# A change to a kernel

A Trainium2 kernel in Tile. Each change is traced through the code before it is run; then its result is given, and at the end why.

## The inputs

From the reference program:

~~~python
D_MODEL = 1024
BATCH = 1
SEQ = 1024
DEPTH = 1
DEC_BATCH = 1
DEC_SEQ = 1024
PAST_LEN = 128
D_MIX = D_MODEL
MLA_HEADS = 4
NOPE_DIM = 128
ROPE_DIM = 64
V_DIM = 128
QK_DIM = NOPE_DIM + ROPE_DIM
Q_LORA = 256
KV_LORA = 128
ROPE_THETA = 10000.0
Q_BLOCK = 128
MLA_WIDTH = MLA_HEADS * V_DIM
FOURIER_WIDTH = D_MIX - MLA_WIDTH
F_GROUPS = 8
F_GROUP_DIM = FOURIER_WIDTH // F_GROUPS
D_IN = Q_LORA + KV_LORA + ROPE_DIM + FOURIER_WIDTH
D_FF = int(math.ceil(8 * D_MODEL / 3 / 256) * 256)
N_MOD = 6
EPS = 1e-6
kernel_name = "hybrid_mla_fnet_adaln_encoder"
_drawn_inputs = setup_inputs
def setup_inputs(seed: int = 0) -> dict:
    key = jax.random.key(seed)
    ks = jax.random.split(key, 24)
    f32 = jnp.float32
    def nrm(k, shape, fan_in, mult=1.0):
        return jax.random.normal(k, shape, f32) * (mult * fan_in ** -0.5)
    def gain(k, shape):
        return 1.0 + 0.05 * jax.random.normal(k, shape, f32)
    return {
        "x_prompt": jax.random.normal(ks[0], (BATCH, SEQ, D_MODEL), f32),
        "x_sample": jax.random.normal(ks[1], (DEC_BATCH, DEC_SEQ, D_MODEL), f32),
        "c_prompt": jax.random.normal(ks[2], (BATCH, D_MODEL), f32),
        "c_sample": jax.random.normal(ks[3], (DEC_BATCH, D_MODEL), f32),
        "w_ada": nrm(ks[4], (DEPTH, D_MODEL, N_MOD * D_MODEL), D_MODEL, 0.5),
        "b_ada": 0.02 * jax.random.normal(ks[5], (DEPTH, N_MOD * D_MODEL), f32),
        "g_mix": gain(ks[6], (DEPTH, D_MODEL)),
        "w_in": nrm(ks[7], (DEPTH, D_MODEL, D_IN), D_MODEL),
        "g_q_lat": gain(ks[8], (DEPTH, Q_LORA)),
        "w_uq": nrm(ks[9], (DEPTH, Q_LORA, MLA_HEADS * QK_DIM), Q_LORA),
        "g_kv_lat": gain(ks[10], (DEPTH, KV_LORA)),
        "w_ukv": nrm(ks[11], (DEPTH, KV_LORA, MLA_HEADS * (NOPE_DIM + V_DIM)), KV_LORA),
        "w_four": nrm(ks[12], (DEPTH, F_GROUPS, F_GROUP_DIM, F_GROUP_DIM), F_GROUP_DIM),
        "w_out": nrm(ks[13], (DEPTH, D_MIX, D_MODEL), D_MIX),
        "g_ffn": gain(ks[14], (DEPTH, D_MODEL)),
        "w_gate": nrm(ks[15], (DEPTH, D_MODEL, D_FF), D_MODEL),
        "w_up": nrm(ks[16], (DEPTH, D_MODEL, D_FF), D_MODEL),
        "w_down": nrm(ks[17], (DEPTH, D_FF, D_MODEL), D_FF),
        "g_final": gain(ks[18], (D_MODEL,)),
    }
def setup_inputs(seed=0):
    import zlib
    import numpy as np
    out = dict(_drawn_inputs(seed))
    spreads = {}
    factors = {'b_ada': 2.799,
     'g_mix': 6.41,
     'g_q_lat': 8.0,
     'w_uq': 3.144,
     'g_kv_lat': 8.0,
     'g_ffn': 3.898}
    for name, (base, spread) in spreads.items():
        noise = np.random.default_rng([zlib.crc32(name.encode()), seed]).standard_normal(out[name].shape)
        drawn = base * np.exp(spread * noise) if base else spread * noise
        out[name] = __import__('jax').numpy.asarray(drawn.astype(out[name].dtype))
    for name, factor in factors.items():
        out[name] = (out[name] * factor).astype(out[name].dtype)
    return out
~~~

## The kernel

This version passes the check below. Parts that the changes do not touch are left out, as marked.

~~~python
import functools
import math
from contextlib import ExitStack
import numpy as np
import concourse.bass as bass
import concourse.tile as tile
from concourse import mybir
from concourse.masks import make_identity
from concourse._compat import with_exitstack
F32 = mybir.dt.float32
F32R = mybir.dt.float32r
BF16 = mybir.dt.bfloat16
# ... lines 13 to 17 left out
P = 128
D = 1024
N = 1024
NC = D // P
HEADS = 4
NOPE = 128
ROPE = 64
VD = 128
QL = 256
KVL = 128
# ... lines 28 to 34 stand in the diff
EPS = 1e-6
SCALE = 1.0 / math.sqrt(NOPE + ROPE)
NCOS = 256
NNYQ = 24
NZC = NCOS + NNYQ
NZS = 256
NCS = NZC + NZS
NTE = 258
NT = 514
@with_exitstack
def hybrid_encoder_kernel(ctx: ExitStack, tc: tile.TileContext, a: dict):
    nc = tc.nc
    here = {}
    def rd(t):
        return t.bitcast(F32)
    def split(hi, lo, src):
        here["a"] = nc.scalar.copy(hi, src).ins
        here["v"] = nc.vector.tensor_tensor(out=lo, in0=src, in1=rd(hi), op=ALU.subtract).ins
    def behind():
        st = ExitStack()
        st.enter_context(tc.issue_after(here["a"]))
        st.enter_context(tc.issue_after(here["v"]))
# ... lines 57 to 61 left out
    const = ctx.enter_context(tc.tile_pool(name="const", bufs=1))
    tiny = ctx.enter_context(tc.tile_pool(name="tiny", bufs=4))
    dram = ctx.enter_context(tc.tile_pool(name="dram", bufs=1, space=DRAM))
    ident = const.tile([P, P], F32, name="ident")
    make_identity(nc, ident)
    identr = const.tile([P, P], F32R, name="identr")
    nc.vector.tensor_copy(identr, ident)
# ... lines 69 to 72 left out
    def rstd(ms, n):
        v = tiny.tile([P, 2], F32, name="rs_v")[:, :n]
        y = tiny.tile([P, 2], F32, name="rs_y")[:, :n]
        w = tiny.tile([P, 2], F32, name="rs_w")[:, :n]
        r = tiny.tile([P, 2], F32, name="rs_r")[:, :n]
        nc.gpsimd.tensor_scalar(out=v, in0=ms, scalar1=EPS, scalar2=None, op0=ALU.add)
        nc.gpsimd.tensor_tensor(out=y, in0=v, in1=mhalf[:, :n], op=ALU.pow)
        nc.gpsimd.tensor_tensor(out=w, in0=y, in1=y, op=ALU.mult)
        nc.gpsimd.tensor_tensor(out=w, in0=w, in1=v, op=ALU.mult)
        nc.gpsimd.tensor_scalar(out=w, in0=w, scalar1=-0.5, scalar2=1.5, op0=ALU.mult, op1=ALU.add)
        here["p"] = nc.gpsimd.tensor_tensor(out=r, in0=w, in1=y, op=ALU.mult).ins
        return r
    s1 = [const.tile([P, NC], F32, name=f"s1_{s}") for s in range(2)]
    sh1 = [const.tile([P, NC], F32, name=f"sh1_{s}") for s in range(2)]
    s2 = [const.tile([P, NC], F32, name=f"s2_{s}") for s in range(2)]
    sh2 = [const.tile([P, NC], F32, name=f"sh2_{s}") for s in range(2)]
# ... lines 89 to 91 left out
    wo_d = dram.tile([P, 4, D], F32, name="wo_d")
    wm_d = [dram.tile([P, 4, D], F32, name=f"wm_d{s}") for s in range(2)]
    wn_d = [dram.tile([NNYQ, D], F32, name=f"wn_d{s}") for s in range(2)]
# ... lines 95 to 97 left out
    fo_d = [dram.tile([N, D], F32, name=f"fo_d{s}") for s in range(2)]
    x2_d = [dram.tile([N, D], F32, name=f"x2_d{s}") for s in range(2)]
    s_d = [dram.tile([7, NF // 2, P, 512], F32, name=f"s_d{s}") for s in range(2)]
    t_d = dram.tile([4, NF // 2, P, 512], F32, name="t_d")
    h2_d = [dram.tile([P, NC, N], F32, name=f"h2_d{s}") for s in range(2)]
    xs = [a["x0"], a["x1"]]
# ... lines 104 to 106 left out
    def add(out, x, y, eng):
        eng.tensor_tensor(out=out, in0=x, in1=y, op=ALU.add)
    def rows(j, u):
        return slice(512 * u + P * j, 512 * u + P * j + P)
    def mod_vecs(mr, bank, bT, gT, bcol, gi, sv, shv):
        pt = bank().rearrange("p (a b) -> p a b", a=4)
        for c in range(4):
            nc.tensor.transpose(pt[:, c, :], mr[:, c * P : (c + 1) * P], ident)
        for s in range(2):
            for j in range(2):
                nc.vector.tensor_tensor(
                    out=shv[s][:, 4 * j : 4 * j + 4], in0=pt[:, :, 32 * j + s],
                    in1=bT[:, bcol + 4 * j : bcol + 4 * j + 4], op=ALU.add)
                nc.vector.tensor_tensor(
                    out=sv[s][:, 4 * j : 4 * j + 4], in0=pt[:, :, 64 + 32 * j + s],
                    in1=bT[:, bcol + 8 + 4 * j : bcol + 12 + 4 * j], op=ALU.add)
            nc.vector.tensor_scalar(out=sv[s], in0=sv[s], scalar1=1.0, scalar2=None, op0=ALU.add)
            nc.vector.tensor_tensor(out=sv[s], in0=sv[s], in1=gT[:, gi, :], op=ALU.mult)
# ... lines 125 to 129 left out
    with ExitStack() as st:
# ... lines 131 to 134 left out
        def bank():
            return pp.tile([P, 512], F32, tag="b", name="bank")
        def xtile():
            return w2.tile([P, D], F32, tag="x", name="xt", bufs=4)
        def stile(name):
            return w.tile([P, 512], F32, tag="sk", name=name, bufs=3)
        wuqT = w.tile([P, HEADS, QL], F32, tag="hh0", name="wuqT")
# ... lines 142 to 168 left out
        def mod_mm(key, c, wt):
            if c == 0:
                mods[key] = bank()
# ... lines 172 to 174 left out
        def mod_row(key):
            mr = stile("modrow")
            nc.vector.tensor_copy(mr, mods.pop(key))
            return mr
        def fold_loads():
            wukT = w.tile([P, HEADS, KVL], F32, tag="lh", name="wukT", bufs=2)
            nc.sync.dma_start(wukT, a["wukT"])
            nc.sync.dma_start(wuqT, a["wuqT"])
            gkvr = w.tile([P, KVL], F32, tag="t1", name="gkvr", bufs=2)
# ... lines 184 to 187 left out
        def fold_q(wukT, gkvr, gq):
            for h in range(HEADS):
                ps = bank().rearrange("p (a b) -> p a b", a=4)
                for c in range(2):
                    nc.tensor.matmul(ps[:, c, :], wuqT[:, h, c * P : (c + 1) * P], wukT[:, h, :], start=True, stop=True)
                    nc.vector.scalar_tensor_tensor(
                        out=wq[:, c, h * P : (h + 1) * P], in0=ps[:, c, :], scalar=gq[:, c : c + 1], in1=gkvr,
                        op0=ALU.mult, op1=ALU.mult)
# ... lines 196 to 198 left out
        def fold_out(h, wo2, wuvT, gq):
            for g in range(2):
                gs = slice(512 * g, 512 * g + 512)
                ps = bank()
                nc.tensor.matmul(ps, wuvT[:, h, :], wo2[:, h % 2, gs], start=True, stop=True)
                so = stile("so")
                nc.vector.tensor_scalar(out=so, in0=ps, scalar1=gq[:, 2:3], scalar2=None, op0=ALU.mult)
                (nc.gpsimd if h < 2 else nc.sync).dma_start(wo_d[:, h, gs], so)
        def fold_pe(wpe, gq):
            for c in range(2):
                nc.vector.tensor_scalar(
                    out=wq[:, c, 512:768], in0=wpe[:, c, :], scalar1=gq[:, c : c + 1], scalar2=None, op0=ALU.mult)
            nc.gpsimd.dma_start(wq_d, wq)
        def small_weights():
            w4 = w.tile([P, 4, 2, GD], F32, tag="gah0", name="w4")
            nc.sync.dma_start(w4, a["w4"])
            for b in range(2):
                pr = slice(64 * b, 64 * b + 64)
# ... lines 217 to 223 left out
        def extras():
# ... lines 225 to 233 left out
            for c in range(NC):
                if c + 1 < NC:
                    nxt = mod_load(c + 1, cols1, wada_tile())
# ... lines 237 to 298 left out
        def norm(k):
            s, j = pairs[k]
            ms = tiny.tile([P, 2], F32, name="ms")
            xt = []
            for u in range(2):
                t = xtile()
                nc.sync.dma_start(t, xs[s][rows(j, u), :])
                jk = w.tile([P, D], BF16, tag="junk", name="junk", bufs=1)
                nc.scalar.activation(jk, t, AF.Square, scale=1.0 / 32.0, accum_out=ms[:, u : u + 1])
                xt.append(t)
            r = rstd(ms, 2)
            for u in range(2):
                nc.vector.tensor_scalar(out=xt[u], in0=xt[u], scalar1=r[:, u : u + 1], scalar2=None, op0=ALU.mult)
            st1["x", k] = xt
        def flip(k, g):
            s, j = pairs[k]
            if g == 0:
                st1["hf", k] = w2.tile([P, NC, 2, P], F32, tag="hf", name="hf", bufs=1)
                st1["hh", k] = w.tile([P, NC, 2, P], F32R, tag=f"hh{k % 2}", name="hh")
                st1["hl", k] = w.tile([P, NC, 2, P], F32R, tag=f"hl{k % 2}", name="hl")
            hf, xt = st1["hf", k], st1["x", k]
            pt = bank().rearrange("p (c u t) -> p c u t", c=2, u=2)
            for c in range(2):
                for u in range(2):
                    cc = 2 * g + c
                    nc.tensor.transpose(pt[:, c, u, :], xt[u][:, cc * P : (cc + 1) * P], ident)
            for c in range(2):
                cc = 2 * g + c
                nc.scalar.activation(hf[:, cc], pt[:, c], AF.Identity, bias=sh1[s][:, cc : cc + 1], scale=s1[s][:, cc : cc + 1])
            gs = slice(2 * g, 2 * g + 2)
            split(st1["hh", k][:, gs], st1["hl", k][:, gs], hf[:, gs])
        def evenodd(k):
            hf = st1.pop(("hf", k))
            eo = []
            for i, op in enumerate((ALU.add, ALU.subtract)):
# ... lines 334 to 336 left out
                for g in range(2):
                    gs = slice(4 * g, 4 * g + 4)
                    nc.gpsimd.tensor_tensor(out=f[:, gs], in0=hf[:, gs, 0, :], in1=hf[:, gs, 1, :], op=op)
                    split(fh[:, gs], fl[:, gs], f[:, gs])
                eo.append((fh, fl))
            st1["eo", k] = eo
        def zproj(k, u):
            s, j = pairs[k]
            hh, hl_ = st1["hh", k], st1["hl", k]
            ti = 4 * u + j
            pz = bank()
            for c in range(NC):
                mm3(pz[:, :DZ], hh[:, c, u, :], hl_[:, c, u, :], wz_h[:, c, :], wz_l[:, c, :], c == 0, c == NC - 1)
            jk = w.tile([P, D], BF16, tag="junk", name="junk", bufs=1)
            mz = tiny.tile([P, 2], F32, name="mz")
            nc.scalar.activation(jk[:, :QL], pz[:, :QL], AF.Square, scale=1.0 / 16.0, accum_out=mz[:, 0:1])
            nc.scalar.activation(jk[:, QL : QL + KVL], pz[:, QL : QL + KVL], AF.Square, scale=1.0 / math.sqrt(KVL),
                                 accum_out=mz[:, 1:2])
            rz = rstd(mz, 2)
            sk = stile("lat")
            kp = pz[:, QL + KVL : DZ]
            t1 = w.tile([P, 2 * ROPE], F32, tag="t1", name="t1", bufs=2)
            nc.vector.tensor_tensor(out=t1[:, :64], in0=kp, in1=ropec[:, ti, :], op=ALU.mult)
            nc.vector.tensor_tensor(out=t1[:, 64:96], in0=kp[:, 32:], in1=ropes[:, ti, :32], op=ALU.mult)
            nc.vector.tensor_tensor(out=t1[:, 96:], in0=kp[:, :32], in1=ropes[:, ti, 32:], op=ALU.mult)
            for d in range(2):
                nc.gpsimd.tensor_tensor(out=sk[:, 384 + 64 * d : 448 + 64 * d], in0=t1[:, :64], in1=t1[:, 64:], op=ALU.add)
            nc.vector.tensor_scalar(out=sk[:, :QL], in0=pz[:, :QL], scalar1=rz[:, 0:1], scalar2=None, op0=ALU.mult)
            nc.vector.tensor_scalar(out=sk[:, QL : QL + KVL], in0=pz[:, QL : QL + KVL], scalar1=rz[:, 1:2],
                                    scalar2=None, op0=ALU.mult)
# ... lines 367 to 371 left out
        def latents(k, u):
            s, j = pairs[k]
            ti = 4 * u + j
            sk = st1.pop(("sk", k, u))
            pl = bank()
            for c in range(4):
                nc.tensor.transpose(pl[:, c * P : (c + 1) * P], sk[:, c * P : (c + 1) * P], ident)
# ... lines 379 to 383 left out
        def fourier_in(k, i):
# ... lines 385 to 387 left out
            pc = bank()
# ... lines 389 to 392 left out
            if i == 1 and j == 0:
                po = bank()
# ... lines 395 to 406 left out
        wuvT = w.tile([P, HEADS, KVL], F32, tag="gah1", name="wuvT")
        nc.sync.dma_start(wuvT, a["wuvT"])
        wo2 = wo_load(0, wide("hf", (P, 2, D)))
        wpe = w.tile([P, 2, HEADS * ROPE], F32, tag="lh", name="wpe", bufs=2)
# ... lines 411 to 431 left out
        mod_vecs(mod_row(0), bank, bT, gT, 0, 0, s1, sh1)
        nc.sync.dma_start(c2, a["c2"])
        wf = []
        for q in range(2):
            wf.append(wada_tile())
# ... lines 437 to 449 left out
        def pair(k):
# ... lines 451 to 455 left out
            next(more, None)
# ... lines 457 to 461 left out
            next(more, None)
            fourier_in(k, 0)
            latents(k, 1)
            next(more, None)
# ... lines 466 to 472 left out
        assert next(more, 1) == 1
        p1b.close()
# ... lines 475 to 477 left out
        def raw_tile(name):
            return wr.tile([P, NT], F32, tag="raw", name=name, bufs=8)
        raws = {}
        for k, n in enumerate((NT, 512)):
            for c in range(4):
                raws[k, c] = raw_tile("raw")
                nc.sync.dma_start(raws[k, c][:, :n], a["tcos" if k == 0 else "tsin"][:, c, :])
        tb[0] = [wr.tile([P, 4, NT], F32R, name=f"tb0{i}") for i in range(2)]
        pair(nk - 1)
# ... lines 487 to 492 stand in the diff
        lat = [(e if s == 0 else lp).tile([P, 2, N], F32R, tag=f"lat{s}{i}", name=f"lat{s}{i}") for i in range(2)]
        ckv = [e.tile([P, 8, KVL], F32R, tag=f"ckv{i}", name=f"ckv{i}", bufs=1) for i in range(2)]
        for i in range(2):
            nc.sync.dma_start(rd(lat[i]), lat_d[s][i][:, 2:4, :])
        for i in range(2):
            nc.sync.dma_start(rd(ckv[i]), ckv_d[s][i])
        S[s] = (lat, ckv)
    def load_q(s, b):
        ql = [e.tile([P, 2, 256], F32R, tag=f"ql{i}", name=f"ql{i}", bufs=2) for i in range(2)]
        for i in range(2):
            nc.sync.dma_start(rd(ql[i]), lat_d[s][i][:, 0:2, 256 * b : 256 * b + 256])
        S["q", s, b] = ql
# ... lines 505 to 521 left out
    with ExitStack() as st:
# ... lines 523 to 526 left out
        def bank2():
            return pp.tile([P, 512], F32, tag="b", name="bank")
        zh, wms = {}, {}
        def zsplit(s):
# ... lines 531 to 533 left out
            for k, src in enumerate((zc[s], zs[s])):
                for c in range(0, 4, 2):
                    split(z[k][0][:, c : c + 2], z[k][1][:, c : c + 2], src[:, c : c + 2])
# ... lines 537 to 540 left out
        def dft(s):
            z, od = zh.pop(s)
# ... lines 543 to 545 left out
            for q in (0, 2, 1):
                m = NNYQ if q == 2 else P
                sl = slice(P * q, P * q + m)
# ... lines 549 to 560 left out
                for o, v in ((slice(0, 256), pe[:m, :256]), (slice(256, 512), po[:m, :256]), (slice(512, 514), pe[:m, 256:NTE])):
                    split(ah[:, o], al[:, o], v)
                if q == 2:
                    nc.vector.tensor_scalar(out=al, in0=al, scalar1=cmask[:m, 1:2], scalar2=None, op0=ALU.mult)
                    nc.vector.scalar_tensor_tensor(out=ny, in0=rd(ah), scalar=cmask[:m, 0:1], in1=al,
                                                   op0=ALU.mult, op1=ALU.add)
            for q in range(2):
                sl = slice(P * q, P * q + P)
# ... lines 569 to 573 left out
        def prep_wm(s):
            wm = [w.tile([P, 4, D], F32R, tag=f"wm{i}", name=f"wm{i}", bufs=1) for i in range(2)]
            wn = w.tile([NNYQ, D], F32R, tag="wn", name="wn", bufs=1)
            for c in range(4):
                for g in range(2):
                    gs = slice(512 * g, 512 * g + 512)
# ... lines 580 to 582 left out
            for g in range(2):
                gs = slice(512 * g, 512 * g + 512)
# ... lines 585 to 589 left out
                nc.vector.tensor_scalar(out=wnr, in0=wnr, scalar1=cmask[:NNYQ, 3:4], scalar2=None, op0=ALU.mult)
                nc.vector.scalar_tensor_tensor(out=wn[:, gs], in0=rd(wnh), scalar=cmask[:NNYQ, 2:3], in1=wnr,
                                               op0=ALU.mult, op1=ALU.add)
            wms[s] = (wm, wn)
        def dc_prep(s, ABn):
# ... lines 595 to 600 left out
            add(cd, cd, ce, nc.vector)
# ... lines 602 to 606 left out
        def fourier_out(s, ABn, j):
            A, B, ny = ABn
            wm, wn = wms[s]
            js = slice(P * j, P * j + P)
            if j == 0:
                dl = dls.pop(s)
            for g in range(2):
                gs = slice(512 * g, 512 * g + 512)
# ... lines 615 to 624 left out
                add(ed[1], ea, pb, nc.vector)
                if j == 0:
                    pn = [bank2() for _ in range(3)]
# ... lines 628 to 631 left out
                    for q, f in enumerate((add, add, sub)):
                        f(ed[1][0:1, :], ed[1][0:1, :], pn[q][0:1, :], nc.vector)
                for u in range(2):
                    nc.sync.dma_start(fo_d[s][rows(j, u), gs], ed[u])
# ... lines 636 to 649 left out
        def mod2(c):
            if c + 3 < NC and c >= 0:
                mod2_load(c + 3)
            if c >= 0:
                if c == 0:
                    chunks["ps"] = bank2()
                wt = chunks.pop(c)
# ... lines 657 to 659 left out
        def mod2_load(c):
            chunks[c] = wa.tile([P, 4, 512], F32, tag="wada2", name="wada2", bufs=4)
            nc.sync.dma_start(chunks[c], a["w_ada"][c * P : (c + 1) * P, 3 * D : 3 * D + 2048].rearrange("p (j n) -> p j n", n=512))
        for c in range(3):
            mod2_load(c)
        for s in range(2):
            for j in (1, 2, 3, 0):
                fourier_out(s, abn, j)
                if j == 1:
                    dc_prep(s, abn)
                if s == 0:
                    n = (1, 2, 3, 0).index(j)
                    mod2(2 * n)
                    mod2(2 * n + 1)
            if s == 0:
                mr = wa.tile([P, 512], F32, name="modrow2")
                nc.vector.tensor_copy(mr, chunks.pop("ps"))
# ... lines 677 to 682 stand in the diff
                wq_h, wq_l, rc, rs = stage3_loads()
    P2.close()
    zpool.close()
    tail = ExitStack()
    tl = tail.enter_context(tc.tile_pool(name="p4", bufs=1, side="right", reuse_waits="tile"))
    tl_ps = tail.enter_context(tc.tile_pool(name="p4_ps", bufs=1, space=PSUM, side="right", reuse_waits="tile"))
    wv = [tl.tile([P, HEADS, D], F32R, tag=f"wv{i}", name=f"wv{i}") for i in range(2)]
    def gbank():
        return tl_ps.tile([P, 512], F32, tag="g", name="gb", bufs=2)
    def tbank(name, dt=F32):
        return tl_ps.tile([P, 4, P], dt, tag="t", name=name, bufs=2)
# ... lines 694 to 701 stand in the diff
        us = slice(u * P, u * P + P)
        gs = slice(512 * g, 512 * g + 512)
# ... lines 704 to 714 stand in the diff
        r = rstd(ms[:, 0:1], 1)
        nc.vector.tensor_scalar(out=xn, in0=x2, scalar1=r[:, 0:1], scalar2=None, op0=ALU.mult)
        S["xn", s, b, u] = xn
    def flip_h(s, b, u):
        r0 = (2 * b + u) * P
        xn = S.pop(("xn", s, b, u))
        for g in range(2):
            ht = tl.tile([P, 4, P], F32, tag="ht", name="ht", bufs=2)
            pt = tbank("pht")
            for c in range(4):
                nc.tensor.transpose(pt[:, c, :], xn[:, (4 * g + c) * P : (4 * g + c + 1) * P], ident)
            for c in range(4):
                cc = 4 * g + c
                nc.scalar.activation(ht[:, c, :], pt[:, c, :], AF.Identity,
                                     bias=sh2[s][:, cc : cc + 1], scale=s2[s][:, cc : cc + 1])
            nc.sync.dma_start(h2_d[s][:, 4 * g : 4 * g + 4, r0 : r0 + P], ht)
    def out_step(s, b, i):
        if i == 0:
            out_load(s, b, 0)
            out_load(s, b, 1)
        if i < 4:
            out_proj(s, b, i // 2, i % 2)
        if i in (1, 3):
            norm2(s, b, i // 2, tl)
        if i in (3, 5):
            flip_h(s, b, i // 4)
    with ExitStack() as st:
# ... lines 742 to 744 left out
        def rope_q(s, b, u):
            ql = S["q", s, b]
            ti = 2 * b + u
            us = slice(u * P, u * P + P)
            pq = gbank()
            for c in range(2):
                mm3(pq[:, :256], ql[0][:, c, us], ql[1][:, c, us], wq_h[:, c, 512:], wq_l[:, c, 512:], c == 0, c == 1)
            pv = pq[:, :256].rearrange("p (h r) -> p h r", h=HEADS)
            t1 = half("qt1").rearrange("p (k h r) -> p k h r", k=2, h=HEADS)
            cb = rc[:, ti : ti + 1, :].broadcast_to([P, HEADS, ROPE])
            sb = rs[:, ti : ti + 1, :].broadcast_to([P, HEADS, ROPE])
# ... lines 756 to 762 stand in the diff
            S["sk", s, b, u] = sk
        def rope_flip(s, b, u):
            sk = S.pop(("sk", s, b, u))
            pt = tbank("pqt", F32R)
            for h in range(HEADS):
                nc.tensor.transpose(pt[:, h, :], sk[:, h, :], identr)
            qp = w.tile([P, HEADS, P], F32R, tag="qp", name="qp", bufs=4)
            nc.scalar.copy(qp, rd(pt))
            S["qp", s, b, u] = qp
        def absorb_q(s, b, h):
            ql = S["q", s, b]
            pq = gbank()
            hs = slice(h * P, h * P + P)
# ... lines 776 to 779 left out
            S["qa", s, b, h] = qa
        def scores(s, b, h, u):
            lat = S[s][0]
            qa, qp = S["qa", s, b, h], S["qp", s, b, u]
            us = slice(u * P, u * P + P)
            ps = pp.tile([P, N], F32, tag="s", name="ps_s", bufs=2)
            for g in range(2):
                gs = slice(512 * g, 512 * g + 512)
# ... lines 788 to 793 left out
            mx = tiny.tile([P, 1], F32, name="mx")
            nb = tiny.tile([P, 1], F32, name="nb")
            sm = tiny.tile([P, 1], F32, name="sm")
            rr = tiny.tile([P, 1], F32, name="rr")
            nc.vector.tensor_reduce(out=mx, in_=ps, axis=AX.X, op=ALU.max)
            nc.vector.tensor_scalar(out=nb, in0=mx, scalar1=-SCALE, scalar2=None, op0=ALU.mult)
            p = w.tile([P, N], F32, tag="p", name="p", bufs=3)
            nc.scalar.activation(p, ps, AF.Exp, bias=nb, scale=SCALE, accum_out=sm)
            nc.vector.reciprocal(rr, sm)
            nc.vector.tensor_scalar(out=p, in0=p, scalar1=rr[:, 0:1], scalar2=None, op0=ALU.mult)
            S["p", s, b, h, u] = p
        def flip_p(s, b, h, u):
            p = S.pop(("p", s, b, h, u))
            if u == 0:
                S["pt", s, b, h] = [w.tile([P, 8, 2, P], F32R, tag=f"pt{k}", name=f"pt{k}", bufs=2) for k in range(2)]
            pth, ptl = S["pt", s, b, h]
            for g in range(2):
                pt = tbank("ppt")
                for c in range(4):
                    nc.tensor.transpose(pt[:, c, :], p[:, (4 * g + c) * P : (4 * g + c + 1) * P], ident)
                split(pth[:, 4 * g : 4 * g + 4, u, :], ptl[:, 4 * g : 4 * g + 4, u, :], pt)
        def values(s, b, h):
            ckv = S[s][1]
            pth, ptl = S.pop(("pt", s, b, h))
            if h == 0:
                S["o", s, b] = [tl.tile([P, HEADS, 256], F32R, tag=f"o{i}", name=f"o{i}", bufs=3) for i in range(2)]
            o = S["o", s, b]
            po = gbank()
            for c in range(8):
                mm3(po[:, :256], ckv[0][:, c, :], ckv[1][:, c, :], pth[:, c], ptl[:, c], c == 0, c == 7)
            split(o[0][:, h, :], o[1][:, h, :], po[:, :256])
        for u in range(2):
            rope_q(0, 0, u)
        absorb_q(0, 0, 0)
        for u in range(2):
            rope_flip(0, 0, u)
        items = [(s, b, h, u) for s in range(2) for b in range(4) for h in range(HEADS) for u in range(2)]
        nit = len(items)
        def gate_half(s, g):
            S["ga"] = e.tile([P, 512], F32, tag="gah", name="gah")
            nc.sync.dma_start(S["ga"], ga_d[32 * g + s, :].partition_broadcast(P))
        def comb_h(s, c):
            A = e.tile([P, 4, 512], F32, tag="lat00", name="hca")
            B = e.tile([P, 4, 512], F32, tag="lat01", name="hcb")
            for i in range(2):
                nc.sync.dma_start(A[:, 2 * i : 2 * i + 2, :], h2_d[s][:, c + 4 * i, :].rearrange("p (a b) -> p a b", a=2))
            a11, a21, a12, a22 = (A[:, i, :] for i in range(4))
            with tc.issue_after(here["p"]):
                add(B[:, 0, :], a21, a22, nc.gpsimd)
# ... lines 843 to 846 left out
        def wv_load(s, g):
            gs = slice(512 * g, 512 * g + 512)
            for h in range(HEADS):
# ... lines 850 to 856 left out
                nc.gpsimd.tensor_tensor(out=raw, in0=raw, in1=S["ga"], op=ALU.mult)
                if s == 0:
                    split(wv[0][:, h, gs], wv[1][:, h, gs], raw)
                else:
                    S["wv", h, g] = raw
        def wv_split(i):
            h, g = i % 4, i // 4
            gs = slice(512 * g, 512 * g + 512)
            split(wv[0][:, h, gs], wv[1][:, h, gs], S.pop(("wv", h, g)))
        todo = {k: [] for k in range(nit)}
        for g in range(2):
            todo[2 + 3 * g].append(lambda g=g: gate_half(0, g))
            todo[2 + 3 * g].append(lambda g=g: wv_load(0, g))
            todo[34 + g].append(lambda g=g: gate_half(1, g))
            todo[34 + g].append(lambda g=g: wv_load(1, g))
        for i in range(8):
# ... lines 873 to 879 stand in the diff
                nxt = items[k + 8 - k % 8] if k + 8 - k % 8 < nit else None
                i = k % 8
                if nxt is not None:
                    if i == 0:
                        load_q(*nxt[:2])
                    if i == 3 and nxt[1] == 0:
                        load_seq(nxt[0], w)
                    if i in (3, 4):
                        rope_q(*nxt[:2], i - 3)
                    if i in (5, 6):
                        rope_flip(*nxt[:2], i - 5)
                if u == 1 and k + 1 < nit:
                    absorb_q(*items[k + 1][:3])
            if 0 <= k - 1 < nit:
                flip_p(*items[k - 1])
            if 0 <= k - 3 < nit and (k - 3) % 2 == 1:
                values(*items[k - 3][:3])
            m = k - 11
            if 0 <= m < 8 * NOUT:
                out_step(*divmod(m // 8, 4), m % 8)
            for f in todo.get(k, ()):
                f()
    with ExitStack() as st:
# ... lines 903 to 909 stand in the diff
            raw = {}
            def load(i):
                k = HK[i]
                src = h2_d[s][:, HSRC[k][0] : HSRC[k][0] + 4, 512 * HSRC[k][1] : 512 * HSRC[k][1] + 512] \
                    if isinstance(HSRC[k], tuple) else hc_d[s][:, :, HSRC[k], :]
                if HSTAGE[s][i] is None:
                    raw[k] = [val() for _ in range(4)]
                    for c in range(4):
                        nc.sync.dma_start(raw[k][c], src[:, c, :])
                else:
                    t = quad(HSTAGE[s][i])
# ... lines 921 to 929 stand in the diff
                    if HSTAGE[s][i] is None:
                        for cc in range(c, c + n):
                            split(H[k][0][:, cc, :], H[k][1][:, cc, :], raw[k][cc])
                    else:
                        split(H[k][0][:, c : c + n, :], H[k][1][:, c : c + n, :], raw[k][:, c : c + n, :])
# ... lines 935 to 961 stand in the diff
        def bank():
            return pp.tile([P, 512], F32, tag="b", name="bank")
        def val():
            return w5.tile([P, 512], F32, tag="v", name="val", bufs=VALS)
        def hl(v):
            h = w5.tile([P, 512], F32R, tag="wh", name="wh", bufs=8)
            l = w5.tile([P, 512], F32R, tag="wl", name="wl", bufs=8)
            split(h, l, v)
            return h, l
        gf, first_w = None, None
        order = [fi + half * (NF // 2) for fi in range(NF // 2) for half in range(2)]
        pending = []
# ... lines 974 to 982 stand in the diff
                sub(t2, b22, t1, nc.gpsimd)
                sub(t4, b21, t2, nc.gpsimd)
                sub(t3, b22, b12, nc.gpsimd)
                return [b11, t2, b21, t3, t1, t4, b22]
            def comb_h(s, c):
                a11, a21, a12, a22 = (val() for _ in range(4))
                for t, e, u in ((a11, 0, 0), (a21, 0, 1), (a12, 4, 0), (a22, 4, 1)):
                    nc.sync.dma_start(t, h2_d[s][:, c + e, 512 * u : 512 * u + 512])
                sb = val()
                add(a22, a21, a22, nc.gpsimd)
# ... lines 993 to 997 left out
            def down_combos(f):
                wd_ = a["w_down"]
                b1 = w5.tile([P, 2, 512], F32, tag="ga", name="tdb", bufs=1)
                nc.sync.dma_start(b1, wd_[f * P : f * P + P, :].rearrange("p (a b) -> p a b", a=2))
                r2 = slice((f + NF // 2) * P, (f + NF // 2) * P + P)
                b21 = val()
                nc.sync.dma_start(b21, wd_[r2, :512])
                b22 = val()
                nc.sync.dma_start(b22, wd_[r2, 512:])
                t2 = val()
# ... lines 1008 to 1016 left out
            def prod(ps, k, wt, first):
                wh, wl = wt
                for c in range(4):
                    cs = slice(c * P, c * P + P)
# ... lines 1021 to 1023 left out
            def put_s(fi, A):
# ... lines 1025 to 1028 left out
                v1 = val()
                add(v1, a21, a22, nc.gpsimd)
                store_s(4, fi, v1, nc.gpsimd)
                sub(a21, a11, a21, nc.gpsimd)
                store_s(6, fi, a21, nc.gpsimd)
                v2 = val()
                sub(v2, v1, a11, nc.gpsimd)
                store_s(5, fi, v2, nc.gpsimd)
                v4 = val()
                sub(v4, a12, v2, nc.gpsimd)
                store_s(2, fi, v4, nc.gpsimd)
            wts = first_w or [hl(v) for v in combos(0)]
            A = {}
            late = None
            for n, f in enumerate(order):
                cur, nxt = wts, []
                src = combos(n + 1) if n + 1 < NF else None
                if late is not None:
                    put_s(*late)
                    late = None
                elif s == 0 and n > 0:
                    down_combos(n // 2)
                    if n % 4 == 1 and n < 20:
# ... lines 1052 to 1057 stand in the diff
                step(0, x, 0, True)
                p1 = val()
                nc.scalar.copy(p1, x)
                if pending:
                    with behind():
                        pending.pop(0)()
                step(1, y, 5, True)
                u2 = val()
                add(u2, y, p1, nc.vector)
                step(2, x, 1, False)
                sg = val()
                nc.scalar.activation(sg, x, AF.Silu)
                step(3, y, 6, False)
                u3 = val()
                add(u3, y, p1, nc.vector)
                step(4, z, 4, True)
                add(u3, z, u3, nc.vector)
                step(5, y, 3, False)
                add(p1, y, p1, nc.vector)
                nc.scalar.activation(p1, p1, AF.Silu)
                nc.vector.tensor_tensor(out=u3, in0=p1, in1=u3, op=ALU.mult)
                step(6, z, 2, False)
                add(u2, z, u2, nc.vector)
                nc.vector.tensor_tensor(out=u2, in0=sg, in1=u2, op=ALU.mult)
# ... lines 1082 to 1086 left out
                wts = nxt
            put_s(*late)
            ga = w5.tile([P, D], F32, tag="ga", name="ga2", bufs=1)
            if gf is None:
                gf = w5.tile([P, D], F32, name="gf")
# ... lines 1092 to 1096 left out
            def put_next(f):
                next(prep1, None)
            wd = a["w_down"]
            def bsrc(k, f):
                r1 = slice(f * P, f * P + P)
                r2 = slice((f + NF // 2) * P, (f + NF // 2) * P + P)
                return {0: wd[r1, :512], 1: wd[r2, :512], 2: wd[r2, 512:], 3: t_d[0, f], 4: t_d[1, f], 5: t_d[2, f], 6: t_d[3, f]}[k]
            def prod2(ps, k, first, last, hook=None):
                for f in range(NF // 2):
                    if f % 2 == 0:
                        raw2 = w.tile([P, 2, 2, 512], F32, tag=f"X{f // 2 % 2}", name="draw", bufs=1)
# ... lines 1108 to 1110 left out
                    ah, al = hl(raw[:, 0, :])
                    bh, bl = hl(raw[:, 1, :])
                    for t in range(4):
                        tt = slice(t * P, t * P + P)
                        mm3(ps[t], ah[:, tt], al[:, tt], bh, bl, first and f == 0, last and f == NF // 2 - 1, not first)
                    if hook is not None:
                        hook(f)
            def resid(v, t, g, ps, s=s, ga=ga):
                gs = slice(512 * g[1], 512 * g[1] + 512)
                r0 = 512 * g[0] + P * t
                xr = val()
                nc.sync.dma_start(xr, x2_d[s][r0 : r0 + P, gs])
                nc.vector.tensor_tensor(out=v, in0=(v if ps is None else ps), in1=ga[:, gs], op=ALU.mult)
                add(v, v, xr, nc.gpsimd)
            def rows_out(v0, v1, half, todo_r, gap, s=s, resid=resid):
                ms, rr = {}, {}
                def squares(t):
                    m = tiny.tile([P, 2], F32, name="ms3")
                    mt = tiny.tile([P, 1], F32, name="mt3")
                    jk = val()
                    nc.scalar.activation(jk, v0[t], AF.Square, scale=1.0 / 32.0, accum_out=m[:, 0:1])
                    nc.scalar.activation(jk, v1[t], AF.Square, scale=1.0 / 32.0, accum_out=m[:, 1:2])
                    add(mt, m[:, 0:1], m[:, 1:2], nc.gpsimd)
                    rr[t] = rstd(mt, 1)
                def store(t):
                    r0 = 512 * half + P * t
                    for g, v in enumerate((v0[t], v1[t])):
                        gs = slice(512 * g, 512 * g + 512)
                        nc.vector.scalar_tensor_tensor(out=v, in0=v, scalar=rr[t][:, 0:1], in1=gf[:, gs],
                                                       op0=ALU.mult, op1=ALU.mult)
                        nc.sync.dma_start(ys[s][r0 : r0 + P, gs], v)
# ... lines 1142 to 1149 left out
            X = [bank() for _ in range(4)]
            Y = [bank() for _ in range(4)]
            prod2(X, 0, True, True)
            p1 = [val() for _ in range(4)]
            for t in range(4):
                nc.scalar.copy(p1[t], X[t])
            prod2(Y, 5, True, True, put_next)
            u2 = [val() for _ in range(4)]
            for t in range(4):
                add(u2[t], Y[t], p1[t], nc.vector)
            prod2(X, 1, False, True, put_next)
            c11 = [val() for _ in range(4)]
            for t in range(4):
                resid(c11[t], t, (0, 0), X[t])
            prod2(Y, 6, False, True, put_next)
            u3 = [val() for _ in range(4)]
            for t in range(4):
                add(u3[t], Y[t], p1[t], nc.vector)
            Z = [bank() for _ in range(4)]
            prod2(Z, 4, True, True)
            for t in range(4):
                add(u3[t], Z[t], u3[t], nc.vector)
                resid(u3[t], t, (1, 1), None)
            for _ in prep1:
                pass
            prod2(Y, 3, False, True)
            for t in range(4):
                add(p1[t], Y[t], p1[t], nc.vector)
            steps = rows_out(p1, u3, 1, lambda resid, t, v=p1: resid(v[t], t, (1, 0), None), 2)
            def out_next(f):
                if steps:
                    with behind():
                        steps.pop(0)()
            prod2(Z, 2, False, True, out_next)
            if s == 0:
                first_w = [hl(v) for v in combos(0)]
            for t in range(4):
                add(u2[t], Z[t], u2[t], nc.vector)
# ... lines 1188 to 1197 left out
def _constants():
    slots = _slots()
# ... lines 1200 to 1206 left out
    cc = np.arange(GD)
    ch = np.cos(2 * np.pi * cc[:, None] * l[None, :] / GD) / 256.0
    ch[:, 0] *= 0.5
    sh = np.sin(2 * np.pi * cc[:, None] * l[None, :] / GD) / 256.0
    sh[:, 0] = np.cos(np.pi * cc) / 256.0
# ... lines 1212 to 1233 left out
def _layout(i):
    slots = _slots()
# ... lines 1236 to 1247 left out
    wgu = np.stack([sq["w_gate"], sq["w_up"]]).reshape(2, NC, P, NF, P).transpose(0, 3, 2, 1, 4)
# ... lines 1249 to 1279 left out
~~~

## The check

Each version is built for the chip and then run in the instruction-level simulator with its race detector on. The run must end, and the outputs must be finite and agree with the reference within bounds. A version can fail by a data race, a semaphore race, a deadlock, NaN or inf, wrong values, a read of memory that it has not written, or a refusal by the build. The simulator fills memory that was never written with NaN and refuses most reads of bytes that still belong to an earlier tile. Tile gives a tile its slot at its first write; tiles of one tag take their slots in the order in which the code first writes them, while other ready work may be reordered; a deadlock over slots is found when the kernel is built.

## Change 1, to the kernel above

~~~diff
--- before.py
+++ after.py
@@ -28,7 +28,7 @@
 DZ = QL + KVL + ROPE
 G = 8
 GD = 64
-NOUT = 5
+NOUT = 6
 VALS = 18
 FF = 2816
 NF = FF // P
@@ -487,6 +487,9 @@
         for c in range(4):
             split(tb[0][0][:, c, :], tb[0][1][:, c, :], raws[0, c])
     S = {}
+    def add_x(s, b):
+        bs = slice(256 * b, 256 * b + 256)
+        nc.gpsimd.dma_start(fo_d[s][bs, :], xs[s][bs, :], accum_op=ALU.add)
     def half(name):
         return e.tile([P, 512], F32, tag="hv", name=name, bufs=2)
     def load_seq(s, lp=None):
@@ -677,6 +680,8 @@
                 abn = dft(1)
                 prep_wm(1)
                 mod_vecs(mr, bank2, bT, gT, 24, 1, s2, sh2)
+                for b in range(4):
+                    add_x(0, b)
                 early.close()
                 E3 = ExitStack()
                 e = E3.enter_context(tc.tile_pool(name="p3e", bufs=1, side="left", reuse_waits="tile"))
@@ -694,8 +699,7 @@
     def out_load(s, b, u):
         r0 = (2 * b + u) * P
         x2 = tl.tile([P, D], F32, tag="x2", name="x2", bufs=2)
-        nc.sync.dma_start(x2, xs[s][r0 : r0 + P, :])
-        nc.gpsimd.dma_start(x2, fo_d[s][r0 : r0 + P, :], accum_op=ALU.add)
+        nc.sync.dma_start(x2, fo_d[s][r0 : r0 + P, :])
         S["x2", s, b, u] = x2
     def out_proj(s, b, u, g):
         o, x2 = S["o", s, b], S["x2", s, b, u]
@@ -704,11 +708,11 @@
         pm = gbank()
         for h in range(HEADS):
             mm3(pm, o[0][:, h, us], o[1][:, h, us], wv[0][:, h, gs], wv[1][:, h, gs], h == 0, h == HEADS - 1)
-        add(x2[:, gs], x2[:, gs], pm, nc.vector)
+        here["v"] = nc.vector.tensor_tensor(out=x2[:, gs], in0=x2[:, gs], in1=pm, op=ALU.add).ins
     def norm2(s, b, u, pool):
         r0 = (2 * b + u) * P
         x2 = S.pop(("x2", s, b, u))
-        nc.sync.dma_start(x2_d[s][r0 : r0 + P, :], x2)
+        (nc.gpsimd if (s, b) == (1, 2) else nc.sync).dma_start(x2_d[s][r0 : r0 + P, :], x2)
         ms = tiny.tile([P, 2], F32, name="ms2")
         xn = pool.tile([P, D], F32, tag="xn", name="xn", bufs=1)
         nc.scalar.activation(xn, x2, AF.Square, scale=1.0 / 32.0, accum_out=ms[:, 0:1])
@@ -756,7 +760,7 @@
             nc.vector.tensor_tensor(out=t1[:, 0], in0=pv, in1=cb, op=ALU.mult)
             nc.vector.tensor_tensor(out=t1[:, 1, :, :32], in0=pv[:, :, 32:], in1=sb[:, :, :32], op=ALU.mult)
             nc.vector.tensor_tensor(out=t1[:, 1, :, 32:], in0=pv[:, :, :32], in1=sb[:, :, 32:], op=ALU.mult)
-            nc.gpsimd.tensor_tensor(out=t1[:, 0], in0=t1[:, 0], in1=t1[:, 1], op=ALU.add)
+            here["p"] = nc.gpsimd.tensor_tensor(out=t1[:, 0], in0=t1[:, 0], in1=t1[:, 1], op=ALU.add).ins
             sk = w.tile([P, HEADS, P], F32R, tag="sk", name="qsk", bufs=2)
             nc.scalar.copy(sk[:, :, :64], t1[:, 0])
             nc.vector.tensor_tensor(out=sk[:, :, 64:], in0=t1[:, 0], in1=rd(sk[:, :, :64]), op=ALU.subtract)
@@ -873,7 +877,15 @@
             todo[39 + i // 2].append(lambda i=i: wv_split(i))
         for c in range(4):
             todo[44 + 4 * c].append(lambda c=c: comb_h(0, c))
+            todo[3 + 2 * c].append(lambda c=c: add_x(1, c))
+        for u in range(2):
+            todo[60 + u].append(lambda u=u: out_load(1, 2, u))
         for k in range(nit + 4):
+            if k >= nit:
+                i = k - nit
+                out_proj(1, 2, i // 2, i % 2)
+                if i == 1:
+                    norm2(1, 2, 0, tl)
             if k < nit:
                 s, b, h, u = items[k]
                 scores(s, b, h, u)
@@ -903,7 +915,7 @@
         w = st.enter_context(tc.tile_pool(name="p5", bufs=1, reuse_waits="tile"))
         HK = (0, 5, 1, 6, 4, 3, 2)
         HSRC = {0: (0, 0), 1: (4, 0), 3: (4, 1), 4: 0, 5: 1, 6: 2, 2: 3}
-        HSTAGE = (("H20", "H21", "H30", "H31", "X0", "X1", "X0"), ("H20", "H21", "H30", "H31", "H30", "H20", None))
+        HSTAGE = (("H20", "H21", "H30", "H31", "X0", "H20", "X0"), ("H20", "H21", "H30", "H31", "H30", "H20", None))
         def quad(tag, dt=F32):
             return w.tile([P, 4, 512], dt, tag=tag, name=tag, bufs=1)
         def prep_h(H, s, n):
@@ -921,9 +933,13 @@
                     for c in (0, 2):
                         nc.sync.dma_start(t[:, c : c + 2, :], src[:, c : c + 2, :])
                     raw[k] = t
-            ahead = 6 if s == 0 else 2
+            ahead = 5 if s == 0 else 2
             for i in range(ahead):
                 load(i)
+                if s == 0 and i == 0:
+                    x3_load()
+            if s == 0:
+                yield
             for i, k in enumerate(HK):
                 H[k] = [quad(f"H{k}{j}", F32R) for j in range(2)]
                 for c in range(0, 4, n):
@@ -935,27 +951,54 @@
                     yield
                 if ahead <= i + 2 < len(HK):
                     load(i + 2)
+        def x3_load():
+            t = quad("X1").rearrange("p a b -> p (a b)")
+            for u in range(2):
+                x2 = t[:, D * u : D * u + D]
+                nc.sync.dma_start(x2, fo_d[1][(6 + u) * P : (7 + u) * P, :])
+                S["x2", 1, 3, u] = x2
+        def norm3(u):
+            x2 = S["x2", 1, 3, u]
+            nc.gpsimd.dma_start(x2_d[1][(6 + u) * P : (7 + u) * P, :], x2)
+            ms = tiny.tile([P, 2], F32, name="ms2")
+            jk = tl.tile([P, HEADS * 256], F32, tag="o0", name="jk", bufs=3)
+            nc.scalar.activation(jk, x2, AF.Square, scale=1.0 / 32.0, accum_out=ms[:, 0:1])
+            r = rstd(ms[:, 0:1], 1)
+            nc.vector.tensor_scalar(out=x2, in0=x2, scalar1=r[:, 0:1], scalar2=None, op0=ALU.mult)
+        def flip2(b, xn, bankf, htf):
+            for g in range(4):
+                pt = bankf().rearrange("p (c u t) -> p c u t", c=2, u=2)
+                for c in range(2):
+                    for u in range(2):
+                        nc.tensor.transpose(pt[:, c, u, :], xn[u][:, (2 * g + c) * P : (2 * g + c + 1) * P], ident)
+                ht = htf().rearrange("p (c t) -> p c t", c=2)
+                for c in range(2):
+                    cc = 2 * g + c
+                    nc.scalar.activation(ht[:, c, :], pt[:, c].rearrange("p u t -> p (u t)"), AF.Identity,
+                                         bias=sh2[1][:, cc : cc + 1], scale=s2[1][:, cc : cc + 1])
+                nc.sync.dma_start(h2_d[1][:, 2 * g : 2 * g + 2, 256 * b : 256 * b + 256], ht)
         H = {}
         xb = tail.enter_context(tc.tile_pool(name="p4x", bufs=1, side="right", reuse_waits="tile"))
         prep = prep_h(H, 0, 2)
-        ops = [(b, i) for b in range(NOUT - 4, 4) for i in range(4)]
-        for n in range(len(ops) + 5):
-            if n < len(ops):
-                b, i = ops[n]
-                if i == 0:
-                    out_load(1, b, 0)
-                    out_load(1, b, 1)
-                out_proj(1, b, i // 2, i % 2)
-                if i % 2:
-                    norm2(1, b, i // 2, xb if i == 3 else tl)
-                next(prep, None)
-                if n % 4 == 0:
+        next(prep)
+        norm2(1, 2, 1, xb)
+        def prep_step(n):
+            with tc.issue_after(here["v"]):
+                for _ in range(n):
                     next(prep, None)
-            m = n - 3
-            if 0 <= m < len(ops) and m % 2:
-                flip_h(1, ops[m][0], ops[m][1] // 2)
-        for _ in prep:
-            pass
+        rgu0 = None
+        for n in range(4):
+            out_proj(1, 3, n // 2, n % 2)
+            if n % 2:
+                norm3(n // 2)
+            prep_step(3 if n < 2 else 2)
+            if n == 1:
+                flip2(2, [S.pop(("xn", 1, 2, u)) for u in range(2)], lambda: tbank("pht").rearrange("p a b -> p (a b)"),
+                      lambda: tl.tile([P, 512], F32, tag="ht", name="ht", bufs=2))
+                rgu0 = w.tile([P, 2, 1024], F32, tag="H21", name="rgu0", bufs=1)
+                for i in range(2):
+                    nc.sync.dma_start(rgu0[:, i, :], a["wgu"][i, 0])
+        tail.close()
         tail.close()
         w5 = st.enter_context(tc.tile_pool(name="p5b", bufs=1, side="right", reuse_waits="tile"))
         pp = st.enter_context(tc.tile_pool(name="p5_ps", bufs=8, space=PSUM, reuse_waits="tile"))
@@ -974,9 +1017,12 @@
         for s in range(2):
             def combos(n):
                 f = order[n]
-                r = w.tile([P, 2, 1024], F32, tag=f"X{n % 2}", name="rgu", bufs=1)
-                for i in range(2):
-                    nc.sync.dma_start(r[:, i, :], a["wgu"][i, f])
+                if s == 0 and n == 0:
+                    r = rgu0
+                else:
+                    r = w.tile([P, 2, 1024], F32, tag=f"X{n % 2}", name="rgu", bufs=1)
+                    for i in range(2):
+                        nc.sync.dma_start(r[:, i, :], a["wgu"][i, f])
                 b11, b21, b12, b22 = r[:, 0, :512], r[:, 0, 512:], r[:, 1, :512], r[:, 1, 512:]
                 t1, t2, t3, t4 = val(), val(), val(), val()
                 sub(t1, b12, b11, nc.gpsimd)
@@ -1052,6 +1098,10 @@
                         comb_h(1, n // 4 - 1) if n >= 5 else None
                 def step(j, ps, k, first):
                     prod(ps, k, cur[j], first)
+                    if s == 0 and n == 0:
+                        next(prep, None)
+                        if j == 2:
+                            flip2(3, [S.pop(("x2", 1, 3, u)) for u in range(2)], bank, val)
                     if src is not None:
                         nxt.append(hl(src[j]))
                 x, y, z = bank(), bank(), bank()
~~~

### Trace

1. Hunks in order.
- `NOUT` becomes 6, so `out_step` covers m=0..47, that is (0,0)..(1,1).
- `add_x` accumulates `xs` into `fo_d` by a DRAM-to-DRAM DMA. `out_load` becomes one plain load.
- `out_proj` and `rope_q` record `here["v"]` and `here["p"]`. The `norm2` store for (1,2) moves to the gpsimd queue.
- The k loop gains `add_x(1,c)` at k=3,5,7,9, `out_load(1,2,u)` at k=60,61, and `out_proj(1,2,..)` at k=64..67.
- `HSTAGE[0][5]` moves from X1 to H20, `ahead` becomes 5, and one extra yield is added.
- `x3_load` puts block (1,3) in tag X1. `norm3` and `flip2` are new.
- `rgu0` takes tag H21, and `combos` returns it when `s == 0 and n == 0`.
- `step` advances `prep` and calls `flip2(3, ...)`. `tail.close()` now stands twice.

2. `add_x`. Is accumulation legal on that queue? The Trainium skill's DMA page ties accumulate to GpSimd-issued DMA and warns about another access to the same bytes while one is in flight. The row blocks of 256 are disjoint, each element is named once, and the fp32 dtypes agree. `fo_d[0]` is fully traced by the `for j in (1, 2, 3, 0)` loop before `add_x(0, b)`. `fo_d` is a pool tile, so its readers in `out_load` wait for the accumulation. The sum is unchanged.

3. Attention tail. `out_step` ends at k=58 with m=47. The x2 pair of (1,1) has its last use in `norm2` at m=43, k=54, so the two slots are free for k=60,61. `values(1,2,3)` runs at k=58 and `out_proj(1,2,..)` at k=64..67. Tag o0 has three buffers: (1,1) at k=44, (1,2) at k=52, (1,3) at k=60. `jk` then takes the slots of (1,1) and (1,2), both finished with. The `xn` of (1,2,0) is in `tl` and that of (1,2,1) is in `xb`, so both survive until `flip2(2, ...)`.

4. `flip2` shapes. `bankf()` gives 512 columns viewed as c=2, u=2, t=128. `ht` is 2x256 and goes to `h2_d[1][:, 2g:2g+2, 256b:256b+256]`. Token (2b+u)*128+t lands at column 256b+128u+t, matching `flip_h`. The second `tail.close()` finds an emptied ExitStack, so it does nothing.

5. Prep schedule. The first `next(prep)` does loads 0..4 into H20, H21, H30, H31, X0, and x3 into X1. With n=2 each key has two chunks. `prep_step` runs 3+3+2+2=10 chunks, covering k=0,5,1,6,4. The seven `next(prep)` calls in the first f do load(6), then k=3 after steps 0 and 1 and k=2 after steps 2 and 3. `step(5, y, 3, ..)` and `step(6, z, 2, ..)` come after. load(5) into H20 follows the reads of load(0), and H[2][0] follows the reads of load(5). Those orders hold.

6. X1: is there a slot cycle between x3 and the n=1 weights? At n=0, `src = combos(1)` is traced before `flip2(3, ...)`, so its `rgu` in X1 waits for the transposes that read x3. Its val tiles t1..t4 come ahead of `p1` and `ht` in tag "v", so they hold those back as well. The transposes themselves need only banks: x, y and four pt tiles make 6 of 8, and they need neither val tiles nor `step(2)`. They can be scheduled ahead, after which X1 is freed and the weights load. No cycle here.

7. H21: tile sequence. First comes the load(1) stage (k=5), read at chunks 3 and 4. Then comes `rgu0`, written at n==1 after chunk 6. Third is H[2][1], first written in chunk 13. For that third write `rgu0` must be released, and a release depends on all accessors of the tile. Who reads `rgu0`? The first reader is `wts = first_w or [hl(v) for v in combos(0)]` at s=0, before the f loop. That one precedes chunk 13.

8. Is there another call of `combos(0)` while s is 0? Near the end of the loop body stands:
`if s == 0:`
`    first_w = [hl(v) for v in combos(0)]`
This prepares the weights of the second sequence, but it runs while s is still 0, with the `combos` defined in that pass. Its argument is n=0, so `if s == 0 and n == 0: r = rgu0` is taken again. The old code allocated a fresh tile in X0 there. The new code reads the same `rgu0` again: `sub(t1, b12, b11, ...)`, and `hl` of b11, b21 and b22. The bytes wanted, `a["wgu"][i, 0]`, are the right ones, so the intent hides the lifetime.

9. Consequence. The release of `rgu0` now depends on those late readers. H[2][1] is the next tile of H21 and waits for that release. `step(6, z, 2, False)` at f=0 needs H[2], through `prod(ps, k, ...)`.
Can the late readers run early? `sub(t1, ...)` writes a val tile of tag "v", whose first writes keep code order. Ahead of it in that tag stand all the val tiles of the gate and down phases. For example, at f=1 `p1`, `u2` and `sg` come from the same 18 buffers, and the down phase's `p1` and `u2` depend on products stored by `put_s` after step 6. The late `hl` likewise needs a "wh" slot behind every earlier weight tile, and those are released only by products of later steps. The late readers therefore follow step 6 of f=0.
The cycle closes: H[2][1] waits for the release of `rgu0`, the release waits for the late `combos(0)` and its `hl`, these wait for earlier val and wh tiles, and those wait for step 6, which reads H[2][1]. Unlike X1 in step 6, no reordering gets round it.

10. Could it be a stale read instead? That would need H[2][1] to receive the slot before the late read. The release depends on every traced accessor, so the slot is not handed over first. A stall while slots are being assigned is the earlier event.

11. Weighing. Accumulation, shapes, o0, X1 and the prep order close. The second `combos(0)` with s still 0 keeps `rgu0` alive across the tile that must replace it, on every schedule. The forecast is a slot deadlock found when the kernel is built; a read of bytes belonging to another tile is the less likely form of the same fault.

Verdict before the run: it deadlocks (chance of passing: 4 in 100).

### Result

The version deadlocked.

~~~text
DeadlockException: Deadlock detected!
Tile rgu_9104 (needed by I-9105, InstDMACopy from kernel.py::1025) is waiting for a slot of tag 'X0' of pool 'p5' (bufs=1); all of that tag's slots are held by X0_8939.
Tile tdb_9424 (needed by I-9425, InstDMACopy from kernel.py::1047) is waiting for a slot of tag 'ga' of pool 'p5b' (bufs=1); all of that tag's slots are held by tdb_9115.
Tile H20_12684 (needed by I-12685, InstDMACopy from kernel.py::934) is waiting for a slot of tag 'H20' (without tag= or offset=, a tile's tag is its name) of pool 'p5' (bufs=1); all of that tag's slots are held by H20_8984.
Tile H30_12790 (needed by I-12791, InstDMACopy from kernel.py::934) is waiting for a slot of tag 'H30' (without tag= or offset=, a tile's tag is its name) of pool 'p5' (bufs=1); all of that tag's slots are held by H30_8942.
Tile H21_8985 (needed by I-8987, InstTensorTensor from kernel.py::52) is waiting for a slot of tag 'H21' (without tag= or offset=, a tile's tag is its name) of pool 'p5' (bufs=1); all of that tag's slots are held by rgu0_8807.
Tile rgu_9568 (needed by I-9569, InstDMACopy from kernel.py::1025) is waiting for a slot of tag 'X1' of pool 'p5' (bufs=1); all of that tag's slots are held by rgu_9259.
If the tiles on a line above must be live at the same time, raise bufs= for their tag or give some of them another tag.
  line 1325, in kernel: with _tile.TileContext(nc) as tc:
~~~

## Trying a fix

Steps 7 to 9 of the trace found this fault: H21_8985, which is H[2][1], waits for tag H21 held by rgu0_8807, because the late `combos(0)` still reads `rgu0`. X0_8939, the stage of H[2], therefore stays live and blocks rgu_9104. One repair is to hand `rgu0` over only once.

~~~diff
--- before.py
+++ after.py
@@ -999,4 +999,5 @@
                 for i in range(2):
                     nc.sync.dma_start(rgu0[:, i, :], a["wgu"][i, 0])
+                S["rgu0"] = rgu0
         tail.close()
         tail.close()
@@ -1018,6 +1019,6 @@
             def combos(n):
                 f = order[n]
-                if s == 0 and n == 0:
-                    r = rgu0
+                if n == 0 and "rgu0" in S:
+                    r = S.pop("rgu0")
                 else:
                     r = w.tile([P, 2, 1024], F32, tag=f"X{n % 2}", name="rgu", bufs=1)
~~~

The first `combos(0)` pops the preloaded tile, so its readers all precede H[2][1]. The late call finds no entry and loads a fresh X0 tile, as before the change. The first seven weight pairs fit the eight "wh" and "wl" buffers. X1 needs only six banks for x, y and the four `flip2` tiles before its release. The remaining risk is a data fault in the new tail or accumulation that the build failure hid. Chance of passing: 82 in 100.

The patched version passed the check.

The run confirms that handing the preload over once ends the deadlock, and that the rest of the change then holds in the simulator; the patched version was not run on a chip. The patch cures the fault for the check. Change 1 keeps its preload, its DRAM accumulation and the moved blocks, and no order is added. The late `combos(0)` fetches its weights afresh under X0. The pass shows no other place that needs mending for the check.

## Why change 1 failed

The rule is that a tile gives up its slot only after all its accessors, wherever in the code they stand; it comes from the stated release behaviour, and the late reader follows from the code. Before the change each call of `combos` made its own tile under `tag=f"X{n % 2}"`, so the two calls with argument 0 shared no lifetime, and H21 carried no weights tile.

On a chip. The build stops while the instructions are being ordered, so no program exists and nothing reaches a chip.

The trace in hindsight. Steps 7 to 9 decided it, and they hold; in step 9, "all the val tiles of the gate and down phases" is wider than the print shows, since lines of the down phase after the late `combos(0)` are left out, and the tiles ahead of that call suffice. The recounts hold: 3+3+2+2 = 10 chunks for five keys, `H[2]` in chunks 13 and 14, and m=47 at k=58.

The first result also settles the doubt of step 6. `rgu_9259`, a later weights tile, already holds X1, so x3 and the first weights in that tag had been released. Step 10's stale read did not occur: the message shows `H21_8985` still waiting. Step 9's link through `put_s` leans on `store_s`, whose definition is left out, but the order within tags "v" and "wh" suffices. The pass of the patched version bears out the parts that step 11 counts as sound.

To carry over. When a change preloads a tile into a tag whose slots later tiles need and returns it from a helper under a condition, list every call that meets the condition. A later call can extend the tile's life past the point where the next tile of that tag is needed.
